# A change to a kernel

A Trainium2 kernel in raw Bass. Each change is traced through the code before it is run; then its result is given, and at the end why.

## The inputs

From the reference program:

~~~python
D_MODEL = 1024
BATCH = 1
SEQ = 2048
DEPTH = 2
GRID_W = 64
CTX_LEN = 256
N_EVEN = (DEPTH + 1) // 2
N_ODD = DEPTH // 2
EPS = 1e-6
GLA_HEADS = 4
GLA_DK = 64
GLA_DV = 128
GLA_GATE_RANK = 16
GLA_TAU = 16.0
GLA_CHUNK = 64
MLA_HEADS = 4
MLA_Q_RANK = 256
MLA_KV_RANK = 128
MLA_NOPE = 128
MLA_ROPE = 64
MLA_V = 128
ROPE_BASE = 10000.0
Q_BLOCK = 128
FOURIER_GROUPS = 4
FOURIER_GW = D_MODEL // FOURIER_GROUPS
D_FF = 2816
N_EXPERTS = 8
TOP_K = 2
D_FF_EXPERT = 3584
IN_SPLITS = (GLA_HEADS * GLA_DK, GLA_HEADS * GLA_DK, GLA_HEADS * GLA_DV, GLA_GATE_RANK, GLA_GATE_RANK,
             GLA_HEADS * GLA_DV, MLA_Q_RANK, MLA_KV_RANK, MLA_ROPE)
D_IN = (2 * GLA_HEADS * GLA_DK + 2 * GLA_HEADS * GLA_DV + 2 * GLA_GATE_RANK
        + MLA_Q_RANK + MLA_KV_RANK + MLA_ROPE)
MIX_WIDTH = GLA_HEADS * GLA_DV + MLA_HEADS * MLA_V
kernel_name = "hybrid_gla_mla_fnet_moe_dit"
~~~

The reference program's inputs, by name, type and shape:

~~~text
x: float32 [1, 2048, 1024]
c: float32 [1, 1024]
ctx: float32 [1, 256, 1024]
c_ctx: float32 [1024]
w_mod: float32 [2, 1024, 6144]
b_mod: float32 [2, 6144]
g_mix_pre: float32 [2, 1024]
g_mix_post: float32 [2, 1024]
g_ffn_pre: float32 [2, 1024]
g_ffn_post: float32 [2, 1024]
e_w_in: float32 [1, 1024, 2016]
e_w_gate_f: float32 [1, 16, 256]
e_b_gate_f: float32 [1, 256]
e_w_gate_b: float32 [1, 16, 256]
e_b_gate_b: float32 [1, 256]
e_gla_norm: float32 [1, 128]
e_q_norm: float32 [1, 256]
e_w_uq: float32 [1, 256, 768]
e_kv_norm: float32 [1, 128]
e_w_ukv: float32 [1, 128, 1024]
e_w_o: float32 [1, 1024, 1024]
e_w1: float32 [1, 1024, 2816]
e_w3: float32 [1, 1024, 2816]
e_w2: float32 [1, 2816, 1024]
o_w_o: float32 [1, 1024, 1024]
o_w_router: float32 [1, 1024, 8]
o_w1: float32 [1, 8, 1024, 3584]
o_w3: float32 [1, 8, 1024, 3584]
o_w2: float32 [1, 8, 3584, 1024]
~~~

## The kernel

This version passes the check below. Parts that the changes do not touch are left out, as marked.

~~~python
from contextlib import ExitStack
import numpy as np
import concourse.bass as bass
from concourse import mybir
F32 = mybir.dt.float32
U32 = mybir.dt.uint32
I32 = mybir.dt.int32
ALU = mybir.AluOpType
ACT = mybir.ActivationFunctionType
AXX = mybir.AxisListType.X
P = 128
BANK = 512
D = 1024
KD = D // P
SEQ = 2048
CTX = 256
NT = SEQ // P
# ... lines 18 to 20 left out
HEADS = 4
DK, DV = 64, 128
RANK = 16
QR, KVR, ROPE, NOPE = 256, 128, 64, 128
D_IN = 2016
# ... lines 26 to 34 stand in the diff
            first = self.numbers.pop(0)
            end = first + 1
            while self.numbers and self.numbers[0] == end:
                end += 1
                self.numbers.pop(0)
            self.nc.all_engine_barrier(sems_to_clear=range(first, end))
    def sbuf(self, name, shape, dt=F32):
        return self.ctx.enter_context(self.nc.sbuf_tensor(f"{self.name}_{name}", shape, dt))
    def psum(self, name, shape, dt=F32):
# ... lines 44 to 49 stand in the diff
    return ap.rearrange("(t p) n -> t p n", p=P)[bass.ds(t, 1)].rearrange("a p n -> p (a n)")
def modulation(nc, cc, w_mod, b_mod, g_mix_pre, g_ffn_pre, g_mix_post, g_ffn_post, ident_d, cols_d, gate_d):
    NB = 12
    with ExitStack() as ctx:
        m = Memory(nc, ctx, "mod")
        W = m.sbuf("w", [P, 3, KD, BANK])
        ident = m.sbuf("ident", [P, P])
# ... lines 57 to 72 left out
        w_used, half_read, stored, step = (m.sem(n) for n in ("w_used", "half_read", "stored", "step"))
        wv = w_mod.rearrange("l (k p) (b n) -> l b p k n", p=P, n=BANK)
        block = ctx.enter_context(nc.Block())
        def put(sp, u):
            sp.wait_ge(half_read, u + 1)
            if u:
                sp.wait_ge(stored, 32 * u)
            sp.dma_start(cols_d[u // 2, u % 2], ocol[:, u % 2]).then_inc(stored, 16)
            sp.dma_start(gate_d[u // 2, u % 2:u % 2 + 1], orow[:, u % 2]).then_inc(stored, 16)
        @block.sync
        def _(sp):
# ... lines 84 to 93 left out
            for l in range(2):
                for b in range(NB):
                    n = l * NB + b
                    if n >= 3:
                        sp.wait_ge(w_used, n - 2)
                    sp.dma_start(W[:, n % 3], wv[l, b]).then_inc(w_in[n % 3], 16)
# ... lines 100 to 102 left out
            sp.wait_ge(stored, 4 * 32)
        @block.tensor
        def _(pe):
# ... lines 106 to 109 left out
            for l in range(2):
                for b in range(NB):
# ... lines 112 to 115 left out
                    if seg < 2:
                        for q in range(4):
                            at = (seg * KD + b % 2 * 4 + q) * 2
# ... lines 119 to 125 left out
                    last.then_inc(w_used, 1)
        @block.scalar
        def _(act):
            act.wait_ge(t_copied, 1)
            nc.scalar.activation(ce[:, :], cT[:, :], ACT.Exp, scale=-1.0).then_inc(c_exp, 1)
        @block.vector
        def _(dve):
# ... lines 133 to 142 left out
            for u in range(4):
                l, h = u // 2, u % 2
                dve.wait_ge(w_used, 6 * u + 6)
                if u >= 2:
                    dve.wait_ge(stored, 32 * (u - 1))
# ... lines 148 to 162 left out
def nothing(i, s):
    pass
def staged(eng, pairs, early, front, back, apart=1):
# ... lines 166 to 181 left out
def project(nc, name, src, ntiles, cols_x, cols_c, w, width, dst, ident_d):
    norm = cols_x is not None
    nb = (width + BANK - 1) // BANK
    blocks = [(b * BANK, min(width, (b + 1) * BANK)) for b in range(nb)]
    pairs = ntiles // 2
    with ExitStack() as ctx:
        m = Memory(nc, ctx, name)
        W = m.sbuf("w", [P, KD, width])
        X = m.sbuf("x", [P, 2, D])
# ... lines 191 to 209 left out
        ident_in = m.sem("ident_in")
        x_in = [m.sem(f"x_in{s}") for s in range(2)]
        o_free = [m.sem(f"o_free{s}") for s in range(2)]
        block = ctx.enter_context(nc.Block())
# ... lines 214 to 217 left out
        def _(sp):
            sp.dma_start(ident[:, :], ident_d).then_inc(ident_in, 16)
# ... lines 220 to 223 left out
            for k in range(0, KD, 2):
                sp.dma_start(W[:, k:k + 2], wv[:, k:k + 2]).then_inc(w_loaded, 16)
            for s in range(2):
                sp.sem_inc(o_free[s], 16)
            def load(i, s):
                sp.wait_ge(x_free, i * 2 + s + 1)
                sp.wait_ge(ident_in, 16)
                sp.dma_start(X[:, s], rows(src, i * 2 + s)).then_inc(x_in[s], 16)
            def store(i, s):
                n = i * 2 + s
                sp.wait_ge(banks_a, (n + 2) * len(mine_a))
                sp.wait_ge(banks_v, (n + 2) * len(mine_v))
                sp.wait_ge(ident_in, 16)
                sp.dma_start(rows(dst, i * 2 + s), O[:, s]).then_inc(o_free[s], 16)
# ... lines 238 to 240 left out
        def banks_out(eng, i, s, mine, copied, copy):
            eng.wait_ge(o_free[s], i * 16 + 16)
            for b in mine:
                eng.wait_ge(banks_done, (i * 2 + s + 2) * nb + b + 1)
# ... lines 245 to 247 left out
        def _(act):
# ... lines 249 to 252 left out
            def early(i, s):
                n = i * 2 + s
                if norm:
                    act.wait_ge(x_in[s], i * 16 + 16)
                    act.wait_ge(tr_done, n + 1)
                    nc.scalar.activation(XN[:, s], X[:, s], ACT.Square, accum_out=stat[:, s, 0:1]).then_inc(squared, 1)
# ... lines 259 to 261 left out
            def front(i, s):
                n = i * 2 + s
                act.wait_ge(tr_done, n + 3)
                act.wait_ge(banks_done, (n + 1) * nb)
# ... lines 266 to 278 left out
        def _(dve):
# ... lines 280 to 283 left out
            def early(i, s):
                n = i * 2 + s
                if norm:
# ... lines 287 to 289 left out
                    nc.vector.tensor_scalar(XN[:, s], X[:, s], stat[:, s, 2:3], None, ALU.mult).then_inc(xn_done, 1)
            def front(i, s):
                n = i * 2 + s
                dve.wait_ge(tr_done, n + 3)
                dve.wait_ge(banks_done, (n + 1) * nb)
# ... lines 295 to 304 left out
            staged(dve, pairs, early, front, back)
        @block.tensor
        def _(pe):
            pe.sem_inc(banks_done, 2 * nb)
            pe.sem_inc(tr_done, 2)
            pe.wait_ge(w_loaded, consts + 64)
            pe.wait_ge(ident_in, 16)
            def front(i, s):
# ... lines 313 to 315 left out
                else:
                    pe.wait_ge(x_in[s], i * 16 + 16)
# ... lines 318 to 324 left out
            def back(i, s):
# ... lines 326 to 328 left out
                for b, (a, z) in enumerate(blocks):
                    mine, copied = (mine_a, banks_a) if b in mine_a else (mine_v, banks_v)
                    pe.wait_ge(copied, n * len(mine) + mine.index(b) + 1)
                    for k in range(KD):
                        last = nc.tensor.matmul(psO[:, b, 0:z - a], HT[:, s, k], W[:, k, a:z], start=k == 0, stop=k == KD - 1)
                    last.then_inc(banks_done, 1)
            staged(pe, pairs, nothing, front, back)
def residual(nc, name, y, x, dst, gate, cols, hT_d, ident_d, xn_d=None):
    pairs = NT // 2
    with ExitStack() as ctx:
        m = Memory(nc, ctx, name)
        Y = m.sbuf("y", [P, 2, D])
        X = m.sbuf("x", [P, 2, D])
# ... lines 342 to 347 left out
        ident = m.sbuf("ident", [P, P])
        mod = m.sbuf("mod", [P, 2, KD])
        stat = m.sbuf("stat", [P, 2, 8])
        eps = m.sbuf("eps", [P, 1])
        psT = m.psum("psT", [P, 2, 2, BANK])
# ... lines 353 to 359 stand in the diff
        inv, inv_x = m.sem("inv"), m.sem("inv_x")
        scaled = m.sem("scaled")
        summed = m.sem("summed")
        normed = m.sem("normed")
        tr_done = m.sem("tr_done")
# ... lines 365 to 368 left out
        block = ctx.enter_context(nc.Block())
        nconst = 16 * (2 if cols is not None else 1)
        @block.sync
        def _(sp):
            sp.dma_start(ident[:, :], ident_d).then_inc(ident_in, 16)
            sp.dma_start(G[:, :], gate.rearrange("(a n) -> a n", a=1).to_broadcast([P, D])).then_inc(const_in, 16)
            if cols is not None:
                sp.dma_start(mod[:, :], cols).then_inc(const_in, 16)
            for s in range(2):
# ... lines 378 to 389 stand in the diff
                sp.wait_ge(ident_in, 16)
                sp.dma_start(rows(dst, n), XO[:, s]).then_inc(x_out[s], 16)
            def store_h(i, s):
                n = i * 2 + s
                if cols is None:
                    return
                sp.wait_ge(ht_a, n + 3)
                sp.wait_ge(ht_v, n + 3)
                sp.wait_ge(ident_in, 16)
# ... lines 399 to 411 stand in the diff
            act.wait_ge(eps_set, 1)
            act.wait_ge(const_in, nconst)
            def early(i, s):
                n = i * 2 + s
                act.wait_ge(yx_in[s], i * 32 + 32)
                nc.scalar.activation(junk[:, :], Y[:, s], ACT.Square, accum_out=stat[:, s, 0:1]).then_inc(sq_y, 1)
                act.wait_ge(sq_y, n + 1)
                nc.scalar.activation(stat[:, s, 1:2], stat[:, s, 0:1], ACT.Sqrt, bias=eps[:, 0:1], scale=1.0 / D).then_inc(yroot, 1)
            def front(i, s):
# ... lines 421 to 423 left out
                act.wait_ge(summed, n + 3)
# ... lines 425 to 437 left out
            staged(act, pairs, early, front, back)
        @block.vector
        def _(dve):
            dve.sem_inc(summed, 2)
# ... lines 442 to 444 left out
            def early(i, s):
# ... lines 446 to 449 left out
                nc.vector.scalar_tensor_tensor(T[:, s], Y[:, s], stat[:, s, 2:3], G[:, :], ALU.mult, ALU.mult).then_inc(scaled, 1)
# ... lines 451 to 454 left out
                nc.vector.tensor_tensor(XO[:, s], X[:, s], T[:, s], ALU.add).then_inc(summed, 1)
# ... lines 456 to 476 left out
            staged(dve, pairs, early, front, back)
        @block.tensor
        def _(pe):
            pe.sem_inc(tr_done, 2)
            pe.wait_ge(ident_in, 16)
# ... lines 482 to 492 left out
            staged(pe, pairs, nothing, front, nothing)
def swiglu(nc, name, hT_d, w1, w3, w2, gates_d, y_d, clear=()):
    E, _, F = w1.shape
    FC = F // P
    NB = SEQ // BANK
    TB = BANK // P
    with ExitStack() as ctx:
        m = Memory(nc, ctx, name)
# ... lines 501 to 513 left out
        h_ready = m.sem("h_ready")
        ug_done = m.sem("ug_done")
        silu_done = m.sem("silu_done")
        a_done = m.sem("a_done")
        y_done = m.sem("y_done")
# ... lines 519 to 525 stand in the diff
        npairs = FC // 2
        @block.sync
        def _(sp):
            for k in range(KD):
                sp.dma_start(HT[:, k], hT_d[:, k]).then_inc(h_in, 16)
# ... lines 531 to 535 left out
            with sp.Fori(0, E) as e:
                with sp.Fori(0, npairs) as i:
                    for s in range(2):
# ... lines 539 to 542 left out
                        sp.dma_start(W1[:, s], w1v[bass.ds(e, 1), bass.ds(f, 1)].rearrange("a b p k n -> p (a b k) n")).then_inc(w_in[s], 16)
                        sp.dma_start(W3[:, s], w3v[bass.ds(e, 1), bass.ds(f, 1)].rearrange("a b p k n -> p (a b k) n")).then_inc(w_in[s], 16)
                        sp.dma_start(W2[:, s], w2v[bass.ds(e, 1), bass.ds(f, 1)].rearrange("a b p n -> p (a b n)")).then_inc(w_in[s], 16)
            sp.wait_ge(y_added, 4 + E * FC * per)
# ... lines 547 to 550 left out
        def _(pool):
            if not clear:
                return
            pool.memset(ZERO[:, :], 0.0).then_inc(zero_set, 1)
            pool.wait_ge(zero_set, 1)
            n = clear[0].shape[0] // P
            with pool.Fori(0, n) as t:
                for c in clear:
                    pool.dma_start(rows(c, t), ZERO[:, :]).then_inc(cleared, 16)
            pool.wait_ge(cleared, 16 * n * len(clear))
        @block.tensor
        def _(pe):
            pe.sem_inc(y_done, 2 * per)
            pe.wait_ge(h_in, 16 * (KD + (1 if gates_d is not None else 0)))
            def up(c, ws, s, b):
                n = c * NB + b
                if b == 0:
                    pe.wait_ge(w_in[s], ws * 48 + 48)
                pe.wait_ge(a_done, n + 1)
                for ps, W in ((psU, W1), (psG, W3)):
                    for k in range(KD):
                        last = nc.tensor.matmul(ps[:, b % 2], W[:, s, k], HT[:, k, b * BANK:(b + 1) * BANK],
                                                start=k == 0, stop=k == KD - 1)
                last.then_inc(ug_done, 1)
            def down(c, s, b):
                n = c * NB + b
                pe.wait_ge(a_done, n + 3)
                for t in range(TB):
                    for h in range(2):
                        j = t * 2 + h
                        pe.wait_ge(y_added, c * per + b * TB * 2 + j + 1)
                        nc.tensor.matmul(psY[:, j % 4], A[:, b % 2, t * P:(t + 1) * P], W2[:, s, h * BANK:(h + 1) * BANK],
                                         start=True, stop=True).then_inc(y_done, 1)
            with pe.Fori(0, E) as e:
                with pe.Fori(0, npairs) as i:
                    for s in range(2):
                        ws = e * npairs + i
                        c = ws * 2 + s
                        for b in range(NB + 1):
                            if b < NB:
                                up(c, ws, s, b)
# ... lines 592 to 594 left out
        def _(act):
            act.sem_inc(silu_done, 2)
            with act.Fori(0, E * npairs) as i:
                for s in range(2):
                    for b in range(NB):
                        n = (i * 2 + s) * NB + b
                        act.wait_ge(ug_done, n + 1)
                        act.wait_ge(a_done, n + 1)
                        nc.scalar.activation(S[:, b % 2], psU[:, b % 2], ACT.Silu).then_inc(silu_done, 1)
# ... lines 604 to 635 left out
def mla_prepare(nc, proj_d, q_norm, kv_norm, rope_tok, ident_d, ckvT, krT, ckv, cqT):
    W = D_IN - COL_CQ
    KV, KR = COL_CKV - COL_CQ, COL_KR - COL_CQ
    pairs = NA // 2
    with ExitStack() as ctx:
        m = Memory(nc, ctx, "mp")
        X = m.sbuf("x", [P, 2, W])
# ... lines 643 to 656 left out
        x_in = [m.sem(f"x_in{s}") for s in range(2)]
# ... lines 658 to 662 left out
        block = ctx.enter_context(nc.Block())
        @block.sync
        def _(sp):
            sp.dma_start(ident[:, :], ident_d).then_inc(const_in, 16)
            sp.dma_start(G[:, :], kv_norm.to_broadcast([P, KVR])).then_inc(const_in, 16)
            sp.dma_start(qn[:, :], q_norm).then_inc(const_in, 16)
            sp.wait_ge(const_in, 48)
            def load(i, s):
                n = i * 2 + s
                sp.wait_ge(ready, n + 1)
                sp.wait_ge(const_in, 48)
                sp.dma_start(X[:, s], rows(proj_d[:, COL_CQ:D_IN], n)).then_inc(x_in[s], 16)
                sp.dma_start(RT[:, s], rope_tok.rearrange("(t p) a n -> t p a n", p=P)[bass.ds(n, 1)].rearrange("t p a n -> p (t a) n")).then_inc(x_in[s], 16)
            staged(sp, pairs, load, nothing, nothing)
        @block.scalar
        def _(act):
# ... lines 679 to 681 left out
            def early(i, s):
                n = i * 2 + s
                act.wait_ge(x_in[s], i * 32 + 32)
                nc.scalar.activation(junk[:, 0:QR], X[:, s, 0:QR], ACT.Square, accum_out=stat[:, s, 0:1]).then_inc(squared, 1)
                nc.scalar.activation(junk2[:, :], X[:, s, KV:KV + KVR], ACT.Square, accum_out=stat[:, s, 1:2]).then_inc(squared, 1)
# ... lines 687 to 698 left out
        def _(dve):
# ... lines 700 to 720 left out
            def front(i, s):
# ... lines 722 to 725 left out
                nc.vector.tensor_copy(krT[:, bass.ds(n * P, P)], psK[0:ROPE, s, P:2 * P]).then_inc(out_v, 1)
# ... lines 727 to 741 left out
def mla_attend(nc, w_uq, w_uq_swapped, w_ukT, w_ukv, rope_feat, ident_d, ckvT, krT, ckv, cqT, mix_d):
# ... lines 743 to 749 left out
    with ExitStack() as ctx:
# ... lines 751 to 791 left out
        block = ctx.enter_context(nc.Block())
# ... lines 793 to 807 left out
        def _(sp):
# ... lines 809 to 815 left out
            with sp.Fori(0, NT) as t:
                sp.wait_ge(av_out, t * HEADS + HEADS)
                sp.wait_ge(const_in, NCONST)
                sp.dma_start(rows(mix_d[:, HEADS * DV:2 * HEADS * DV], t), MX[:, :]).then_inc(m_out, 16)
# ... lines 820 to 942 left out
def gla(nc, name, proj_d, w_gate, b_gate, cum_d, rest_d, mask_d, ident_d, o_d, backward):
# ... lines 944 to 946 left out
    QK = HEADS * DK
    pairs = NA // 2
    def place(n):
        if not backward:
            return n
        if isinstance(n, int):
            return NC - 1 - n if n < NC else NA - 1 - n + NC
        return (n * -1) + (NA - 1 + NC)
# ... lines 955 to 960 left out
    with ExitStack() as ctx:
        m = Memory(nc, ctx, name)
        X = m.sbuf("x", [P, 2, 2 * QK])
# ... lines 964 to 975 left out
        AT = m.sbuf("at", [P, HEADS, P])
# ... lines 977 to 990 left out
        x_in = [m.sem(f"x_in{s}") for s in range(2)]
        v_in = [m.sem(f"v_in{s}") for s in range(2)]
        passed = m.sem("passed")
# ... lines 994 to 1013 left out
        stored = [m.sem(f"stored{s}") for s in range(2)]
        block = ctx.enter_context(nc.Block())
        NCONST = 16 * 6
        @block.sync
        def _(sp):
# ... lines 1019 to 1044 left out
            def store(i, s):
                n = i * 2 + s
                if static(i):
                    return
                t = place(n)
                sp.wait_ge(o_out, n - NC + 1)
                sp.wait_ge(const_in, NCONST)
                sp.dma_start(rows(o_d, t + (-NC)), O[:, s]).then_inc(stored[s], 16)
# ... lines 1053 to 1056 left out
        def _(pool):
            pool.memset(WG[:, :], 0.0).then_inc(set_up, 1)
            pool.wait_ge(set_up, 1)
            pool.memset(AT[:, :], 0.0).then_inc(set_up, 1)
            pool.wait_ge(set_up, 2)
            pool.memset(SA[:, :], 0.0).then_inc(set_up, 1)
            pool.wait_ge(set_up, 3)
            pool.memset(ZT[2 * RANK:2 * RANK + 1, :], 1.0).then_inc(set_up, 1)
# ... lines 1065 to 1154 left out
        def _(dve):
# ... lines 1156 to 1181 left out
            def back(i, s):
                n = i * 2 + s
                if not static(i):
                    dve.wait_ge(at_done, n - NC + 1)
                    dve.sem_inc(passed, 1)
                    for b in range(2):
                        at = AT[:, :].rearrange("p (a b) n -> p b a n", b=2)[:, b]
# ... lines 1189 to 1207 left out
def gla_finish(nc, of_d, ob_d, proj_d, g, mix_d):
    pairs = NT // 2
    W = HEADS * DV
    with ExitStack() as ctx:
        m = Memory(nc, ctx, "gf")
        F = m.sbuf("f", [P, 2, W])
# ... lines 1214 to 1223 left out
        summed = m.sem("summed")
# ... lines 1225 to 1230 left out
        stored = [m.sem(f"stored{s}") for s in range(2)]
        block = ctx.enter_context(nc.Block())
        @block.sync
        def _(sp):
# ... lines 1235 to 1239 left out
            def load(i, s):
                n = i * 2 + s
                sp.wait_ge(done, n + 1)
                sp.wait_ge(const_in, 16 * HEADS)
                sp.dma_start(F[:, s], rows(of_d, n)).then_inc(t_in[s], 16)
                sp.dma_start(B[:, s], rows(ob_d, n)).then_inc(t_in[s], 16)
                sp.dma_start(R[:, s], rows(proj_d[:, COL_R:COL_CQ], n + NC)).then_inc(t_in[s], 16)
            def store(i, s):
                n = i * 2 + s
                sp.wait_ge(done, n + 3)
                sp.wait_ge(const_in, 16 * HEADS)
                sp.dma_start(rows(mix_d[:, 0:W], n), M[:, s]).then_inc(stored[s], 16)
# ... lines 1252 to 1290 left out
def fourier_channels(nc, hT_d, dft_d, alt_d, wa_d, wb_d, g_d):
# ... lines 1292 to 1294 left out
    with ExitStack() as ctx:
        m = Memory(nc, ctx, "fc")
        H = m.sbuf("h", [P, 2, KD, BANK])
        AT = m.sbuf("at", [P, 2 * GR, BANK])
# ... lines 1299 to 1301 left out
        WA = m.sbuf("wa", [P, GR, D])
        WB = m.sbuf("wb", [P, GR, D])
        WP = m.sbuf("wp", [P, GR, D])
# ... lines 1305 to 1317 left out
        stored = [m.sem(f"stored{s}") for s in range(2)]
        block = ctx.enter_context(nc.Block())
# ... lines 1320 to 1342 left out
        def _(pe):
            pe.wait_ge(const_in, 80)
            pe.wait_ge(folded, 2)
            for b in range(NB):
# ... lines 1347 to 1362 left out
                for t in range(TB):
                    for c in range(2):
                        for h in range(2):
# ... lines 1366 to 1368 left out
                            W = (WP, WA)[c]
# ... lines 1370 to 1377 left out
        def _(act):
            for b in range(NB):
                act.wait_ge(al_done, b + 1)
                nc.scalar.activation(AL[:, :], psL[0:GR, :], ACT.Copy).then_inc(al_out, 1)
                for t in range(TB):
                    i = b * TB + t
                    act.wait_ge(stored[i % 2], 16 * (i // 2 + 1))
                    for c in range(2):
                        for h in range(2):
                            n = i * 4 + c * 2 + h
                            act.wait_ge(g_done, n + 1)
                            nc.scalar.activation(O[:, i % 2, c, h * BANK:(h + 1) * BANK], psG[:, n % 4], ACT.Copy).then_inc(g_out, 1)
# ... lines 1390 to 1405 left out
def fourier_tokens(nc, g_d, tw_d, y_d):
    J = 4
    TQ = NT // J
    with ExitStack() as ctx:
# ... lines 1410 to 1420 left out
        stored = [m.sem(f"stored{s}") for s in range(2)]
        block = ctx.enter_context(nc.Block())
# ... lines 1423 to 1428 left out
        def first(h, c, j):
            X, Y = buffers(h)
            return ((Y[:, c, j], X[:, c, j], X[:, c, j + 2], ALU.add),
                    (Y[:, c, j + 2], X[:, c, j], X[:, c, j + 2], ALU.subtract))
        def second(h):
            X, Y = buffers(h)
# ... lines 1435 to 1439 left out
        def _(sp):
            for s in range(2):
                sp.sem_inc(stored[s], 16)
            for h in range(2):
# ... lines 1444 to 1449 left out
                with sp.Fori(0, J) as r:
                    for k in range(TQ):
# ... lines 1452 to 1455 left out
                        sp.dma_start(TW[:, s], twv[bass.ds(r, 1), k].rearrange("a p t c n -> p (a t) c n")).then_inc(tw_in[s], 16)
                        sp.wait_ge(y_out, n + 3)
                        sp.wait_ge(g_in, 128 * (h + 1))
                        sp.dma_start(yv[bass.ds(r, 1), k, :, h * BANK:(h + 1) * BANK].rearrange("a p n -> p (a n)"), O[:, s]).then_inc(stored[s], 16)
            for s in range(2):
                sp.wait_ge(stored[s], 16 * (PER + 1))
        @block.gpsimd
        def _(pool):
            for h in range(2):
                pool.wait_ge(g_in, 128 * (h + 1))
                if h:
                    pool.wait_ge(y_done, 2 + PER)
                for out, a, b, op in first(h, 1, 1):
                    nc.gpsimd.tensor_tensor(out, a, b, op).then_inc(p_step, 1)
                pool.wait_ge(v_step, h * 12 + 6)
                pool.wait_ge(p_step, h * 4 + 2)
                for out, a, b, op in second(h)[1][2:]:
                    nc.gpsimd.tensor_tensor(out, a, b, op).then_inc(p_step, 1)
# ... lines 1474 to 1488 left out
        def _(pe):
            pe.sem_inc(y_done, 2)
            for h in range(2):
                X = buffers(h)[0]
# ... lines 1493 to 1506 left out
        def _(act):
            act.sem_inc(y_out, 2)
            with act.Fori(0, 2 * PER // 2) as i:
                for s in range(2):
                    n = i * 2 + s
                    act.wait_ge(y_done, n + 3)
                    act.wait_ge(stored[s], i * 16 + 16)
                    nc.scalar.activation(O[:, s], psY[:, s], ACT.Copy).then_inc(y_out, 1)
def router(nc, hT_d, w_router, iota_d, ident_d, gates_d, picks_d):
    NE = w_router.shape[1]
    NB = SEQ // BANK
    with ExitStack() as ctx:
        m = Memory(nc, ctx, "rt")
        H = m.sbuf("h", [P, 2, KD, BANK])
        W = m.sbuf("w", [P, KD, NE])
# ... lines 1522 to 1536 left out
        l_done, l_out, t_done, chain, ex, stored = (m.sem(n) for n in ("l_done", "l_out", "t_done", "chain", "ex", "stored"))
        block = ctx.enter_context(nc.Block())
        @block.sync
        def _(sp):
            sp.dma_start(W[:, :], w_router.rearrange("(k p) e -> p k e", p=P)).then_inc(const_in, 16)
            sp.dma_start(ident[:, :], ident_d).then_inc(const_in, 16)
            sp.dma_start(IO[:, :], iota_d.to_broadcast([P, NE])).then_inc(const_in, 16)
# ... lines 1544 to 1548 left out
            sp.dma_start(gates_d, ON[:, :]).then_inc(stored, 16)
            sp.dma_start(picks_d, PK[:, :]).then_inc(stored, 16)
            sp.wait_ge(stored, 32)
# ... lines 1552 to 1566 left out
        def _(act):
            act.wait_ge(chain, 3)
            nc.scalar.activation(GG[:, 1], GG[:, 0], ACT.Exp).then_inc(ex, 1)
        @block.vector
        def _(dve):
            for b in range(NB):
                dve.wait_ge(l_done, b + 1)
                nc.vector.tensor_copy(LT[:, b * BANK:(b + 1) * BANK], psL[0:NE, b % 2]).then_inc(l_out, 1)
            dve.wait_ge(t_done, 1)
            nc.vector.tensor_copy(L[:, :], psT[:, 0:NT * NE].rearrange("p (t e) -> p t e", t=NT)).then_inc(chain, 1)
# ... lines 1577 to 1601 left out
NE = 8
MAXB = 44
def positions(nc, gates_d, picks_d, tri_d, ones_d, POS, GK, counts_d):
    with ExitStack() as ctx:
# ... lines 1606 to 1624 left out
        const_in, step, prefix, stored = m.sem("const_in"), m.sem("step"), m.sem("prefix"), m.sem("stored")
        masks, block_out = m.sem("masks"), m.sem("block_out")
        block = ctx.enter_context(nc.Block())
        @block.sync
        def _(sp):
            sp.dma_start(GA[:, :], gates_d).then_inc(const_in, 16)
            sp.dma_start(PK[:, :], picks_d).then_inc(const_in, 16)
            sp.dma_start(TRI[:, :], tri_d).then_inc(const_in, 16)
            sp.dma_start(ONE[:, :], ones_d).then_inc(const_in, 16)
            sp.wait_ge(block_out, 1)
            sp.dma_start(counts_d, CI[0:1, :]).then_inc(stored, 16)
            sp.wait_ge(stored, 16)
        @block.tensor
        def _(pe):
            pe.wait_ge(const_in, 64)
            pe.wait_ge(masks, 1)
            mv = M[:, :].rearrange("p t e -> p (t e)")
            nc.tensor.matmul(psR[:, 0:NT * NE], TRI[:, :], mv, start=True, stop=True)
            nc.tensor.matmul(psC[:, 0:NT * NE], ONE[:, :], mv, start=True, stop=True).then_inc(prefix, 1)
        @block.vector
        def _(dve):
# ... lines 1646 to 1651 left out
            for e in range(NE):
# ... lines 1653 to 1660 left out
            pc = psC[:, 0:NT * NE].rearrange("p (t e) -> p t e", t=NT)
# ... lines 1662 to 1665 left out
            then(nc.vector.tensor_tensor(RK[:, :], psR[:, 0:NT * NE].rearrange("p (t e) -> p t e", t=NT), EX[:, :], ALU.add))
# ... lines 1667 to 1670 left out
            for e in range(1, NE):
# ... lines 1672 to 1680 left out
                then(nc.vector.reduce_sum(PF[:, k], TMP[:, :], AXX))
            nc.vector.tensor_copy(POS[:, :], PF[:, :]).then_inc(block_out, 1)
def spread(nc, xn_d, POS, xs_d):
    with ExitStack() as ctx:
        m = Memory(nc, ctx, "sp")
# ... lines 1686 to 1692 stand in the diff
            for t in range(NT):
                if t >= DEPTH:
                    sp.wait_ge(out[t % DEPTH], 32 * (t // DEPTH))
                sp.dma_start(X[:, t % DEPTH], rows(xn_d, t)).then_inc(x_in[t % DEPTH], 16)
        @block.gpsimd
        def _(pool):
            for t in range(NT):
                s = t % DEPTH
                pool.wait_ge(x_in[s], 16 * (t // DEPTH + 1))
                for k in range(2):
                    pool.indirect_dma_start(out=xs_d, out_offset=bass.IndirectOffsetOnAxis(ap=POS[:, k, t:t + 1], axis=0),
                                            in_=X[:, s], in_offset=None).then_inc(out[s], 16)
            for s in range(DEPTH):
                pool.wait_ge(out[s], 32 * (NT // DEPTH))
def combine(nc, ys_d, POS, GK, y_d):
    pairs = NT // 2
    with ExitStack() as ctx:
        m = Memory(nc, ctx, "cb")
# ... lines 1711 to 1717 stand in the diff
        @block.gpsimd
        def _(pool):
            for t in range(NT):
                if t >= 2:
                    pool.wait_ge(done, t - 1)
                for k in range(2):
                    pool.indirect_dma_start(out=Y[:, t % 2, k], out_offset=None, in_=ys_d,
                                            in_offset=bass.IndirectOffsetOnAxis(ap=POS[:, k, t:t + 1], axis=0)).then_inc(y_in[t % 2], 16)
        @block.vector
        def _(dve):
            for t in range(NT):
                s = t % 2
                dve.wait_ge(y_in[s], 32 * (t // 2 + 1))
                nc.vector.tensor_scalar(T[:, s], Y[:, s, 0], GK[:, 0, t:t + 1], None, ALU.mult).then_inc(first, 1)
                dve.wait_ge(first, t + 1)
                if t >= 2:
                    dve.wait_ge(stored[s], 16 * (t // 2))
                nc.vector.scalar_tensor_tensor(O[:, s], Y[:, s, 1], GK[:, 1, t:t + 1], T[:, s], ALU.mult, ALU.add).then_inc(done, 1)
        @block.sync
        def _(sp):
            for t in range(NT):
                sp.wait_ge(done, t + 1)
                sp.dma_start(rows(y_d, t), O[:, t % 2]).then_inc(stored[t % 2], 16)
            for s in range(2):
                sp.wait_ge(stored[s], 16 * pairs)
def transpose_rows(nc, xs_d, cols, xT_d, ident_d):
    pairs = MAXB // 2
    with ExitStack() as ctx:
        m = Memory(nc, ctx, "tr")
        X = m.sbuf("x", [P, 2, D])
# ... lines 1748 to 1752 left out
        x_in = [m.sem(f"x_in{s}") for s in range(2)]
# ... lines 1754 to 1756 left out
        block = ctx.enter_context(nc.Block())
        @block.sync
        def _(sp):
# ... lines 1760 to 1764 left out
            def load(i, s):
                sp.wait_ge(tr_done, i * 2 + s + 1)
                sp.wait_ge(const_in, 32)
                sp.dma_start(X[:, s], rows(xs_d, i * 2 + s)).then_inc(x_in[s], 16)
            def store(i, s):
                n = i * 2 + s
                sp.wait_ge(ht_a, n + 3)
                sp.wait_ge(ht_v, n + 3)
                sp.wait_ge(const_in, 32)
                sp.dma_start(xT_d[:, :, bass.ds(n * P, P)], HT[:, s]).then_inc(h_out[s], 16)
            staged(sp, pairs, load, nothing, store)
# ... lines 1776 to 1778 left out
        def _(pe):
            pe.sem_inc(tr_done, 2)
            pe.wait_ge(const_in, 32)
            def front(i, s):
                n = i * 2 + s
                pe.wait_ge(x_in[s], i * 16 + 16)
                pe.wait_ge(ht_a, n + 1)
                pe.wait_ge(ht_v, n + 1)
                for k in range(KD):
                    last = nc.tensor.transpose(psT[:, s, k // 4, k % 4 * P:(k % 4 + 1) * P], X[:, s, k * P:(k + 1) * P], ident[:, :])
                last.then_inc(tr_done, 1)
            staged(pe, pairs, nothing, front, nothing)
        @block.scalar
        def _(act):
            act.sem_inc(ht_a, 2)
            act.wait_ge(const_in, 32)
            def front(i, s):
                act.wait_ge(tr_done, i * 2 + s + 3)
                act.wait_ge(h_out[s], i * 16 + 16)
                for k in range(4, 8):
                    last = nc.scalar.activation(HT[:, s, k], psT[:, s, 1, (k - 4) * P:(k - 3) * P], ACT.Identity,
                                                bias=mod[:, 0, k:k + 1], scale=mod[:, 1, k:k + 1])
                last.then_inc(ht_a, 1)
            staged(act, pairs, nothing, front, nothing)
        @block.vector
        def _(dve):
            dve.sem_inc(ht_v, 2)
            dve.wait_ge(const_in, 32)
            def front(i, s):
                dve.wait_ge(tr_done, i * 2 + s + 3)
                dve.wait_ge(h_out[s], i * 16 + 16)
                for k in range(4):
                    last = nc.vector.tensor_scalar(HT[:, s, k], psT[:, s, 0, k * P:(k + 1) * P], mod[:, 1, k:k + 1],
                                                   mod[:, 0, k:k + 1], ALU.mult, ALU.add)
                last.then_inc(ht_v, 1)
            staged(dve, pairs, nothing, front, nothing)
def experts(nc, xT_d, w1, w3, w2, counts_d, ys_d):
    F = w1.shape[2]
    HU = 2
    FC = F // (HU * P)
    HB = NT
    with ExitStack() as ctx:
        m = Memory(nc, ctx, "ex")
        XT = m.sbuf("xt", [P, KD, HB * P])
        YA = m.sbuf("ya", [P, HB, D])
# ... lines 1824 to 1827 left out
        A = m.sbuf("a", [P, HU, P])
        CT = m.sbuf("ct", [1, 2, NE], I32)
        psH = m.psum("psH", [P, HU, BANK])
        psY = m.psum("psY", [P, 2, BANK])
        counts_in = m.sem("counts_in")
# ... lines 1833 to 1851 stand in the diff
            w1v = w1.rearrange("e (k p) (f n) -> e f p k n", p=P, n=HU * P)
            w3v = w3.rearrange("e (k p) (f n) -> e f p k n", p=P, n=HU * P)
            w2v = w2.rearrange("e (f h p) n -> e f p h n", p=P, h=HU)
            with sp.Fori(0, NE) as e:
                with sp.Fori(0, FC // 2) as i:
                    for s in range(2):
                        f = i * 2 + s
                        sp.wait_ge(w_used, e * FC + f + 1)
                        sp.sem_inc(passed_sp, 1)
                        sp.dma_start(W1[:, s], w1v[bass.ds(e, 1), bass.ds(f, 1)].rearrange("a b p k n -> p (a b k) n")).then_inc(w_in[s], 16)
                        sp.dma_start(W3[:, s], w3v[bass.ds(e, 1), bass.ds(f, 1)].rearrange("a b p k n -> p (a b k) n")).then_inc(w_in[s], 16)
                        sp.dma_start(W2[:, s], w2v[bass.ds(e, 1), bass.ds(f, 1)].rearrange("a b p h n -> p (a b h) n")).then_inc(w_in[s], 16)
        @block.gpsimd
# ... lines 1865 to 1877 stand in the diff
                    row = (b0 + j).with_bounds(max_val=MAXB - 1)
# ... lines 1879 to 1928 stand in the diff
            act.wait_ge(counts_in, 16)
            total = (act.value_load(CT[0:1, 1, NE - 1:NE], min_val=0, max_val=MAXB - 2) + nb_last(act)) * FC
            with act.Fori(0, total) as n:
                for h in range(HU):
                    act.wait_ge(up_done, n * HU + h + 1)
                    act.wait_ge(a_done, n * HU + h + 1)
                    nc.scalar.activation(S[:, h], psH[:, h, 0:P], ACT.Silu).then_inc(s_done, 1)
        @block.vector
        def _(dve):
# ... lines 1938 to 1940 left out
            def hidden0(h, n):
                dve.wait_ge(s_done, n * HU + h + 1)
                nc.vector.tensor_tensor(A[:, h], S[:, h], psH[:, h, P:2 * P], ALU.mult).then_inc(a_done, 1)
            def add(j, n, first):
                out = YA[:, bass.ds(j, 1)].rearrange("p a n -> p (a n)")
                for c in range(2):
                    dve.wait_ge(y_done, n * 2 + c + 3)
                    o = out[:, c * BANK:(c + 1) * BANK]
                    if first:
# ... lines 1950 to 1952 left out
            with dve.Fori(0, NE) as e:
                nb, b0 = expert(dve, e)
                def chunk(s, lo, first, second=False):
                    if first:
                        hidden0(0, lo)
                    else:
                        hidden_after(0, lo)
                        add(nb - 1, lo - 1, second)
                    hidden0(1, lo)
                    with dve.Fori(1, nb) as j:
                        hidden_after(0, lo + j)
                        add(j - 1, lo + j - 1, first)
                        hidden0(1, lo + j)
# ... lines 1966 to 1969 left out
                chunk(0, b0 * FC, True)
                chunk(1, b0 * FC + nb, False, True)
                with dve.Fori(1, FC // 2) as i:
                    lo = dve.snap(b0 * FC + nb * (i * 2), min_val=0, max_val=MAXB * FC)
                    chunk(0, lo, False)
# ... lines 1975 to 1980 stand in the diff
    gate = scratch("gate", [2, 2, D])
    proj = scratch("proj", [NA * P, D_IN])
    of, ob = scratch("of", [SEQ, HEADS * DV]), scratch("ob", [SEQ, HEADS * DV])
    mix = scratch("mix", [SEQ, D])
# ... lines 1985 to 1988 left out
    gates, picks = scratch("gates", [P, NT, NE]), scratch("picks", [P, 2, NT])
    xn, xs, ys = scratch("xn", [SEQ, D]), scratch("xs", [MAXB * P, D]), scratch("ys", [MAXB * P, D])
    xsT = scratch("xst", [P, KD, MAXB * P])
    counts = nc.dram_tensor("counts", [1, 2, NE], I32).ap()
# ... lines 1993 to 1998 left out
    with ExitStack() as ctx:
        m = Memory(nc, ctx, "mla")
# ... lines 2001 to 2012 left out
    with ExitStack() as ctx:
        m = Memory(nc, ctx, "moe")
# ... lines 2015 to 2037 left out
    for d, upto, after in (("f", j <= i, j > i), ("b", j >= i, j < i)):
# ... lines 2039 to 2087 left out
~~~

## The check

Each version is built for the chip and then run in the instruction-level simulator with its race detector on. The run must end, and the outputs must be finite and agree with the reference within bounds. A version can fail by a data race, a semaphore race, a deadlock, NaN or inf, wrong values, a read of memory that it has not written, or a refusal by the build. The simulator fills memory that was never written with NaN and refuses most reads of bytes that still belong to an earlier tile.

## Change 1, to the kernel above

~~~diff
--- before.py
+++ after.py
@@ -26,9 +26,13 @@
 COL_Q, COL_K, COL_V, COL_Z, COL_R, COL_CQ, COL_CKV, COL_KR = 0, 256, 512, 1024, 1056, 1568, 1824, 1952
 GRID_W = 64
 class Memory:
+    of_software = []
+    @classmethod
+    def reserve(cls, nc):
+        cls.of_software = [nc.alloc_semaphore(f"software_dma{i}") for i in range(4)]
     def __init__(self, nc, ctx, name):
         self.nc, self.ctx, self.name = nc, ctx, name
-        self.numbers = []
+        self.numbers, self.software_used = [], 0
         ctx.callback(self.zero)
     def zero(self):
         while self.numbers:
@@ -44,6 +48,11 @@
         return self.ctx.enter_context(self.nc.psum_tensor(f"{self.name}_{name}", shape, dt))
     def sem(self, name):
         handle = self.ctx.enter_context(self.nc.semaphore(f"{self.name}_{name}"))
+        self.numbers.append(handle.num)
+        return handle
+    def software_sem(self):
+        handle = self.of_software[self.software_used]
+        self.software_used += 1
         self.numbers.append(handle.num)
         return handle
 def rows(ap, t):
@@ -353,7 +362,8 @@
         const_in = m.sem("const_in")
         ident_in = m.sem("ident_in")
         eps_set = m.sem("eps_set")
-        yx_in = [m.sem(f"yx_in{s}") for s in range(2)]
+        passed = m.sem("passed")
+        yx_in = [m.software_sem() for s in range(2)]
         yroot = m.sem("yroot")
         xroot = m.sem("xroot")
         sq_y, sq_x = m.sem("sq_y"), m.sem("sq_x")
@@ -378,12 +388,6 @@
                 sp.sem_inc(x_out[s], 16)
                 sp.sem_inc(n_out[s], 16)
                 sp.sem_inc(h_out[s], 16)
-            def load(i, s):
-                n = i * 2 + s
-                sp.wait_ge(summed, n + 1)
-                sp.wait_ge(ident_in, 16)
-                sp.dma_start(Y[:, s], rows(y, n)).then_inc(yx_in[s], 16)
-                sp.dma_start(X[:, s], rows(x, n)).then_inc(yx_in[s], 16)
             def store_x(i, s):
                 n = i * 2 + s
                 sp.wait_ge(summed, n + 3)
@@ -399,13 +403,22 @@
                 sp.dma_start(hT_d[:, :, bass.ds(n * P, P)], HT[:, s]).then_inc(h_out[s], 16)
                 if xn_d is not None:
                     sp.dma_start(rows(xn_d, n), XN[:, s]).then_inc(n_out[s], 16)
-            staged(sp, pairs, load, store_x, store_h)
+            staged(sp, pairs, nothing, store_x, store_h)
             if xn_d is not None:
                 for s in range(2):
                     sp.wait_ge(n_out[s], 16 * (pairs + 1))
             for s in range(2):
                 sp.wait_ge(x_out[s], 16 * (pairs + 1))
                 sp.wait_ge(h_out[s], 16 * (pairs + 1) if cols is not None else 16)
+        @block.gpsimd
+        def _(pool):
+            def load(i, s):
+                n = i * 2 + s
+                pool.wait_ge(summed, n + 1)
+                pool.sem_inc(passed, 1)
+                pool.dma_start(Y[:, s], rows(y, n)).then_inc(yx_in[s], 16)
+                pool.dma_start(X[:, s], rows(x, n)).then_inc(yx_in[s], 16)
+            staged(pool, pairs, nothing, load, nothing)
         @block.scalar
         def _(act):
             act.sem_inc(ht_a, 2)
@@ -519,7 +532,7 @@
         y_added = m.sem("y_added")
         zeroed = m.sem("zeroed")
         ZERO = m.sbuf("zero", [P, D])
-        zero_set, cleared = m.sem("zero_set"), m.sem("cleared")
+        zero_set, cleared = m.sem("zero_set"), m.software_sem()
         y_out = m.sem("y_out")
         block = ctx.enter_context(nc.Block())
         per = NB * TB * 2
@@ -1686,7 +1699,7 @@
         DEPTH = 4
         X = m.sbuf("x", [P, DEPTH, D])
         x_in = [m.sem(f"x_in{s}") for s in range(DEPTH)]
-        out = [m.sem(f"out{s}") for s in range(DEPTH)]
+        out = [m.software_sem() for s in range(DEPTH)]
         block = ctx.enter_context(nc.Block())
         @block.sync
         def _(sp):
@@ -1711,7 +1724,7 @@
         Y = m.sbuf("y", [P, 2, 2, D])
         O = m.sbuf("o", [P, 2, D])
         T = m.sbuf("t", [P, 2, D])
-        y_in = [m.sem(f"y_in{s}") for s in range(2)]
+        y_in = [m.software_sem() for s in range(2)]
         first, done = m.sem("first"), m.sem("done")
         stored = [m.sem(f"stored{s}") for s in range(2)]
         block = ctx.enter_context(nc.Block())
@@ -1833,19 +1846,23 @@
         passed_sp, passed_pool = m.sem("passed_sp"), m.sem("passed_pool")
         w_in = [m.sem(f"w_in{s}") for s in range(2)]
         w_used = m.sem("w_used")
-        x_in = m.sem("x_in")
+        x_in = m.software_sem()
+        x_ready = m.sem("x_ready")
+        x_used = m.sem("x_used")
         up_done = m.sem("up_done")
         s_done = m.sem("s_done")
         a_done = m.sem("a_done")
         y_done = m.sem("y_done")
         y_added = m.sem("y_added")
-        stored = m.sem("stored")
+        stored = m.software_sem()
         y_free = m.sem("y_free")
         block = ctx.enter_context(nc.Block())
         def expert(eng, e):
             nb = eng.value_load(CT[0:1, 0, bass.ds(e, 1)], min_val=2, max_val=HB)
             b0 = eng.value_load(CT[0:1, 1, bass.ds(e, 1)], min_val=0, max_val=MAXB - 2)
             return nb, b0
+        def place(row):
+            return (row % HB).with_bounds(min_val=0, max_val=HB - 1)
         @block.sync
         def _(sp):
             sp.dma_start(CT[:, :], counts_d).then_inc(counts_in, 16)
@@ -1865,13 +1882,17 @@
         def _(pool):
             pool.sem_inc(y_free, 1)
             pool.wait_ge(counts_in, 16)
-            with pool.Fori(0, NE) as e:
+            def load(e):
                 nb, b0 = expert(pool, e)
-                pool.wait_ge(w_used, e * FC + 2)
-                pool.sem_inc(passed_pool, 1)
                 with pool.Fori(0, nb) as j:
                     row = (b0 + j).with_bounds(max_val=MAXB - 1)
-                    pool.dma_start(XT[:, :, bass.ds(j * P, P)], xT_d[:, :, bass.ds(row * P, P)]).then_inc(x_in, 16)
+                    pool.wait_ge(x_used, row + 1)
+                    pool.sem_inc(passed_pool, 1)
+                    pool.dma_start(XT[:, :, bass.ds(place(row) * P, P)], xT_d[:, :, bass.ds(row * P, P)]).then_inc(x_in, 16)
+                pool.wait_ge(x_in, (b0 + nb) * 16)
+                pool.sem_inc(x_ready, 1)
+            def store(e):
+                nb, b0 = expert(pool, e)
                 pool.wait_ge(y_added, (b0 + nb) * (FC * 2) + 4)
                 pool.sem_inc(passed_pool, 1)
                 with pool.Fori(0, nb) as j:
@@ -1879,50 +1900,62 @@
                     pool.dma_start(rows(ys_d, row), YA[:, bass.ds(j, 1)].rearrange("p a n -> p (a n)")).then_inc(stored, 16)
                 pool.wait_ge(stored, (b0 + nb) * 16)
                 pool.sem_inc(y_free, 1)
+            load(0)
+            with pool.Fori(1, NE) as e:
+                load(e)
+                store(e - 1)
+            store(NE - 1)
         def nb_last(eng):
             return eng.value_load(CT[0:1, 0, NE - 1:NE], min_val=2, max_val=HB)
         @block.tensor
         def _(pe):
             pe.sem_inc(w_used, 2)
             pe.sem_inc(y_done, 2)
+            pe.sem_inc(x_used, HB)
             pe.wait_ge(counts_in, 16)
-            def up(s, h, j, n):
+            def up(b0, s, h, j, n):
+                at = pe.snap(place((b0 + j).with_bounds(max_val=MAXB - 1)) * P)
                 pe.wait_ge(a_done, n * HU + h + 1)
                 for q, W in enumerate((W1, W3)):
                     for k in range(KD):
-                        last = nc.tensor.matmul(psH[:, h, q * P:(q + 1) * P], W[:, s, k, h * P:(h + 1) * P], XT[:, k, bass.ds(j * P, P)],
+                        last = nc.tensor.matmul(psH[:, h, q * P:(q + 1) * P], W[:, s, k, h * P:(h + 1) * P], XT[:, k, bass.ds(at, P)],
                                                 start=k == 0, stop=k == KD - 1)
                 last.then_inc(up_done, 1)
-            def down(s, n):
+            def down(s, n, final=False):
                 pe.wait_ge(a_done, n * HU + HU + 2)
                 for c in range(2):
                     pe.wait_ge(y_added, n * 2 + c + 3)
                     for h in range(HU):
                         last = nc.tensor.matmul(psY[:, c], A[:, h], W2[:, s, h, c * BANK:(c + 1) * BANK], start=h == 0, stop=h == HU - 1)
+                        if final and c == 0 and h == 0:
+                            last.then_inc(x_used, 1)
                     last.then_inc(y_done, 1)
             with pe.Fori(0, NE) as e:
                 nb, b0 = expert(pe, e)
-                pe.wait_ge(x_in, (b0 + nb) * 16)
-                def chunk(s, lo, first):
-                    up(s, 0, 0, lo)
+                pe.wait_ge(x_ready, e + 1)
+                def chunk(s, lo, first, final):
+                    up(b0, s, 0, 0, lo)
                     if not first:
                         down(1 - s, lo - 1)
                         nc.tensor.drain().then_inc(w_used, 1)
-                    up(s, 1, 0, lo)
+                    up(b0, s, 1, 0, lo)
                     with pe.Fori(1, nb) as j:
-                        up(s, 0, j, lo + j)
-                        down(s, lo + j - 1)
-                        up(s, 1, j, lo + j)
-                def chunk_in(s, lo, first, count):
+                        up(b0, s, 0, j, lo + j)
+                        down(s, lo + j - 1, final)
+                        up(b0, s, 1, j, lo + j)
+                def chunk_in(s, lo, first, count, final=False):
                     pe.wait_ge(w_in[s], count * 48)
-                    chunk(s, lo, first)
+                    chunk(s, lo, first, final)
                 chunk_in(0, b0 * FC, True, e * (FC // 2) + 1)
                 chunk_in(1, b0 * FC + nb, False, e * (FC // 2) + 1)
-                with pe.Fori(1, FC // 2) as i:
+                with pe.Fori(1, FC // 2 - 1) as i:
                     lo = pe.snap(b0 * FC + nb * (i * 2), min_val=0, max_val=MAXB * FC)
                     chunk_in(0, lo, False, e * (FC // 2) + i + 1)
                     chunk_in(1, lo + nb, False, e * (FC // 2) + i + 1)
-                down(1, (b0 + nb) * FC - 1)
+                lo = pe.snap(b0 * FC + nb * (FC - 2), min_val=0, max_val=MAXB * FC)
+                chunk_in(0, lo, False, (e + 1) * (FC // 2))
+                chunk_in(1, lo + nb, False, (e + 1) * (FC // 2), True)
+                down(1, (b0 + nb) * FC - 1, True)
                 nc.tensor.drain().then_inc(w_used, 1)
         @block.scalar
         def _(act):
@@ -1975,6 +2008,7 @@
                     chunk(1, lo + nb, False)
                 add(nb - 1, (b0 + nb) * FC - 1, False)
 def build(nc, a, out):
+    Memory.reserve(nc)
     def scratch(name, shape):
         return nc.dram_tensor(name, shape, F32).ap()
     cols = scratch("cols", [2, 2, P, 2, 2, KD])
~~~

### Trace

1. Hunks in order.
- `Memory`: four semaphores reserved once; `software_sem()` hands them out per phase and appends the number to `numbers`.
- `residual`: new `passed`; `yx_in[0..1]` become reserved semaphores; `load` of `Y[:, s]`, `X[:, s]` moves from `sp` to `pool`, into the `front` place of `staged`, without the `ident_in` wait.
- `swiglu` `cleared`, `spread` `out[0..3]`, `combine` `y_in[0..1]`: reserved semaphores.
- `experts`: `x_in`, `stored` reserved; new `x_ready`, `x_used`, `place(row) = row % HB`.
- `experts` pool: split into `load(e)` and `store(e)`, with `load(e)` ahead of `store(e - 1)`; the `w_used` wait goes; `XT` becomes a ring of 16 blocks.
- `experts` PE: `up` reads `XT` at `at`; `down` raises `x_used` when `final`; the last chunk pair is peeled.
- `build`: `Memory.reserve(nc)`.

2. Reserved semaphores. Use per phase: residual 2, swiglu 1, spread 4, combine 2, experts 2. The highest index is 3, inside `range(4)`. `zero` pops numbers and merges only consecutive ones, so an unsorted list just gives more ranges, and every number is cleared. Is a DMA increment still in flight at the clear? The last value of each is waited for in the phase: `act.wait_ge(yx_in[s], i * 32 + 32)` reaches 256 at i = 7, `pool.wait_ge(cleared, ...)`, `pool.wait_ge(out[s], 128)`, `dve.wait_ge(y_in[s], 256)` at t = 14 and 15, and `x_in` and `stored` at `(b0 + nb) * 16` for expert 7. Each phase therefore starts them at 0.

3. Residual load, overwrite of `Y` and `X`. `dve.sem_inc(summed, 2)` lets n = 0 and 1 pass `summed >= 1` and `>= 2`. n = 2 needs 3, the add of tile 0; n = 15 needs 16, the add of tile 13, the previous user of slot 1. That add reads `X[:, s]` and `T[:, s]`; `T` comes from `Y[:, s]` and `stat[:, s, 2:3]`, which descends from ACT's `Square` of `Y[:, s]`. The DVE waits of that chain are left out and are not changed by the diff. The printed guard `pool.wait_ge(summed, n + 1)` stands ahead of both DMAs.

4. Residual, removed and moved parts. The dropped `sp.wait_ge(ident_in, 16)` guards nothing the loads touch; PE keeps its own `pe.wait_ge(ident_in, 16)`. Can `yx_in[s] >= i * 32 + 32` be met by a mix of trips? Both DMAs of trip i total exactly that value, and trip i + 1 on that slot is held until tile n is summed. The pool's only wait is on DVE progress for tile n - 2, which needs load n - 2, already issued, so no cycle forms. The body of `staged` is left out. `passed` is only incremented, 16 times. A plain fp32 DRAM to SBUF DMA is legal from GpSimd.

5. Experts constants. FC = 3584 / 256 = 14, HB = 16, MAXB = 44. The old `x_in` count `(b0 + nb) * 16` holds only if `b0` is the running sum of `nb`, so rows are consecutive across experts. `place(row) * P` is at most 1920, plus 128 gives 2048 = `HB * P`. With nb ≤ 16, one expert's rows fall in distinct slots. Pool and PE both form the slot from `b0 + j`.

6. Peeled chunks. The old loop ran i = 1..6; the new runs 1..5. The peeled pair has `lo = b0 * 14 + nb * 12` and count `(e + 1) * 7`, against old i = 6: `nb * 12` and `e * 7 + 7`. They match. The drains on `w_used` stay at 13 plus 1 per expert, as SP's `e * FC + f + 1` expects.

7. Count of `x_used`. It starts at 16. In the final chunk `down(s, lo + j - 1, final)` runs for j = 1..nb-1 and `down(1, ..., True)` once more: nb increments per expert. The `down(1 - s, lo - 1)` at the chunk head passes no `final`. The increment sits on c = 0, h = 0 while `y_done` sits on h = 1, so no matmul carries two. After k blocks are finished the value is 16 + k.

8. Overwrite of `XT`. Row r waits `x_used >= r + 1`. Rows 0..15 pass at once into empty slots. Row 16 needs 17, the first increment, for block 0, slot 0. Row 43 needs 44, 28 increments, block 27, and 43 % 16 = 27 % 16 = 11. Does the increment come after the block's last read? For block j - 1 the last reader is `up(b0, s, 1, j - 1, ...)` of the final chunk, issued before `down(s, lo + j - 1, final)`; for block nb - 1 it is the last `up` before the closing `down`. The Trainium skill, TensorE: Matmul & The Clock Gate, states that matmuls start and end in program order. `XT` is the moving operand there, so the pull-ahead of weight loads does not touch it. The increment is attached to a matmul, not to a sequencer instruction. This guard replaces the removed `w_used` wait.

9. Read of `XT`. `pool.wait_ge(x_in, (b0 + nb) * 16)` is the total of every load issued so far, by the engine that issues them, so partial counts cannot meet it. `pool.sem_inc(x_ready, 1)` follows it, and `pe.wait_ge(x_ready, e + 1)` precedes expert e's first `up`. Every slot PE reads for expert e was written by `load(e)`.

10. Can `load(e)` ahead of `store(e - 1)` deadlock? Take nb = 10 for expert 0 and 16 for expert 1: rows 10..25, and row 25 needs 26, ten increments, all from expert 0. In general r - 16 < b0, since r ≤ b0 + 15, so only earlier experts are needed. Expert e - 1 needs `x_ready >= e`, given in the previous trip, and a free `YA`, which `store(e - 2)` signals on `y_free` before `load(e)` begins. The DVE wait on `y_free` is left out. PE may start expert e before `store(e - 1)`, but `y_added >= (b0 + nb) * 28 + 4` depends only on expert e - 1's adds. The stores run for e = 0..6 in the loop and 7 after it, so the `stored` totals stay cumulative.

11. Build. New expressions include `row % HB`, `bass.ds(e - 1, 1)` and `pe.snap(...)` in each of 24 traced `up` calls. The Trainium skill does not say how many registers that may take. No SBUF or PSUM tensor grows, and seven or so semaphore changes are few.

12. Weighing. No printed line gives a race, a cycle or a wrong index. The riskiest new access is the pool's overwrite of an `XT` slot during the previous expert's last chunk, closed by `pool.wait_ge(x_used, row + 1)` against `last.then_inc(x_used, 1)`. The remaining exposure is a build refusal over the new register expressions. The version is expected to pass.

Verdict before the run: it passes the check (chance of passing: 77 in 100).

### Result

The version failed with a semaphore race.

~~~text
SemaphoreRace: Pool (I-7827) drains, which waits for semaphore $100 software_dma0 to reach 1664, the software DGE's count for the DMAs it queued on it, but the semaphore is at 1408 after being decremented or cleared without a dma_reset: on hardware Pool is still waiting (dma_reset the semaphore before clearing it).
~~~

## Trying a fix

At a drain, Pool expects software_dma0 ($100) to stand at 1664, the total of all DMAs queued on it, but it holds 1408. `software_used` starts at 0 in every `Memory`, so `software_sem()` gives every phase the same first handle. `residual` puts two DMAs of 16 on `yx_in[0]` in each of 8 trips, 256, and `zero` then clears it. In `swiglu`, `cleared` gets `16 * n * len(clear)`, likely 16 * 44 * 2 = 1408. The clear took 256 off the semaphore and not off the software DGE's count: 256 + 1408 = 1664. The reserved, reused handles set this off; step 2 trusted the value 0. A repair must never queue software DMAs on a number again after its clear. `spread`, `combine`, `experts` and later `residual` calls share the slip, so the handout itself is the place.

~~~diff
--- before.py
+++ after.py
@@ -30,8 +30,8 @@
     @classmethod
     def reserve(cls, nc):
-        cls.of_software = [nc.alloc_semaphore(f"software_dma{i}") for i in range(4)]
+        cls.of_software = [nc.alloc_semaphore(f"software_dma{i}") for i in range(24)]
     def __init__(self, nc, ctx, name):
         self.nc, self.ctx, self.name = nc, ctx, name
-        self.numbers, self.software_used = [], 0
+        self.numbers = []
         ctx.callback(self.zero)
     def zero(self):
@@ -52,6 +52,5 @@
         return handle
     def software_sem(self):
-        handle = self.of_software[self.software_used]
-        self.software_used += 1
+        handle = self.of_software.pop(0)
         self.numbers.append(handle.num)
         return handle
~~~

Each phase now takes handles that no earlier phase used, so count and semaphore both start at 0, and the later clear is followed by no new DMA on that number. Likely four `residual` calls take 8 handles, and `swiglu`, `spread`, `combine` and `experts` take 1, 4, 2 and 2: 17 of 24. The calls stand in left-out lines. Twenty more reserved numbers could strain the allocator, and the untested `experts` ring could hide another fault. Chance of passing: 73 in 100.

The patched version passed the check.

The pass confirms that giving each use its own number removes the reported race. Within one execution the patch cures the fault, and it keeps the Pool loads and the `XT` ring. It gives up the set of four, holding 24 numbers; the four `residual` calls, and the factors 44 and 2 that yield the message's 1408, were guesses at left-out lines. "A repair must never queue software DMAs on a number again after its clear" is too strong: the message allows `dma_reset` before the clear. `software_sem` still lists each number for a clear without one, so a repeated execution is unproven. The patched version was not run on a chip.

## Why change 1 failed

The deciding rule comes from the message: the software DGE keeps its own count of queued DMAs, and a clear without `dma_reset` leaves that count standing. The Trainium skill, DMA: Bandwidth & Descriptors, says to dedicate one semaphore, 0 at first DMA use. The original kernel also cleared its Pool DMA semaphores, but each was a per-phase `nc.semaphore`; how the builder handles these is not printed, so the code shown does not settle why that version passed. Only the message states that Pool would hang on hardware.

The trace in hindsight. Step 2 visited the place and closed it too early: "Each phase therefore starts them at 0." It tested only whether an increment was in flight at the clear, and its counts (256, 128, 256) are right. It assumed without checking that the semaphore's value is the only state, so that a clear makes it fit for new Pool DMAs.

The printed code showed the reuse: index 0 carries `yx_in[0]`, `cleared`, `out[0]`, `y_in[0]` and `x_in`, with a clear between phases. That sits badly with the skill's advice to dedicate a DMA semaphore, and should have stayed an open risk.

Step 12 was wrong that no printed line gives a race, since the diff prints the reuse of the handles and `zero` prints the clear. It was also wrong that the remaining exposure was a build refusal: the version was built, and the simulator then reported the semaphore race. The counts in steps 3 to 10 recount correctly, and the patched version leaves the code that they trace as it is.

To carry over. When a change shares or clears a semaphore that GpSimd-issued DMAs increment, check whether it is cleared without `dma_reset` and then used by such DMAs again. Showing that the value is fully waited for and returns to 0 does not close that check.
